# A change to a kernel

A Trainium2 kernel in Tile. Each change is traced through the code before it is run; then its result is given, and at the end why.

## The inputs

From the reference program:

~~~python
D_MODEL = 1024
BATCH = 1
SEQ = 512
DEPTH = 1
MIX_W = D_MODEL
ATT_HEADS = 8
QK_NOPE = 64
QK_ROPE = 32
V_HEAD = 64
ATT_W = ATT_HEADS * V_HEAD
Q_RANK = D_MODEL // 2
KV_RANK = D_MODEL // 4
ROPE_THETA = 10000.0
Q_BLOCK = 128
CONV_CH = MIX_W - ATT_W
CONV_GROUPS = 8
CONV_K = 31
IN_W = Q_RANK + KV_RANK + QK_ROPE + 2 * CONV_CH
PEER_HEADS = 8
PEER_NKEYS = 128
PEER_EXPERTS = PEER_NKEYS * PEER_NKEYS
PEER_TOPK = 16
PEER_DK = 128
PEER_DK_HALF = PEER_DK // 2
PEER_BLOCK = 128
PLE_DIM = 256
EPS = 1e-6
kernel_name = "hymba_mla_conformer_peer_layer"
_drawn_inputs = setup_inputs
def setup_inputs(seed: int = 0) -> dict:
    key = jax.random.key(seed)
    ks = jax.random.split(key, 32)
    f = jnp.float32
    def nrm(k, shape, scale):
        return jax.random.normal(k, shape, f) * scale
    def gain(k, shape):
        return 1.0 + 0.02 * jax.random.normal(k, shape, f)
    L = DEPTH
    x = jax.random.normal(ks[0], (BATCH, SEQ, D_MODEL), f)
    p = jax.random.normal(ks[1], (DEPTH, BATCH, SEQ, PLE_DIM), f)
    offs = jax.random.randint(ks[2], (BATCH, 1), 0, 1024, dtype=jnp.int32)
    positions = offs + jnp.arange(SEQ, dtype=jnp.int32)[None, :]
    return {
        "x": x,
        "p": p,
        "positions": positions,
        "attn_norm": gain(ks[3], (L, D_MODEL)),
        "w_in": nrm(ks[4], (L, D_MODEL, IN_W), D_MODEL ** -0.5),
        "q_norm": gain(ks[5], (L, Q_RANK)),
        "w_uq": nrm(ks[6], (L, Q_RANK, ATT_HEADS * (QK_NOPE + QK_ROPE)), Q_RANK ** -0.5),
        "kv_norm": gain(ks[7], (L, KV_RANK)),
        "w_ukv": nrm(ks[8], (L, KV_RANK, ATT_HEADS * (QK_NOPE + V_HEAD)), KV_RANK ** -0.5),
        "conv_w": nrm(ks[9], (L, CONV_K, CONV_CH), CONV_K ** -0.5),
        "conv_b": nrm(ks[10], (L, CONV_CH), 0.02),
        "conv_ln_g": gain(ks[11], (L, CONV_CH)),
        "conv_ln_b": nrm(ks[12], (L, CONV_CH), 0.02),
        "attn_out_norm": gain(ks[13], (L, ATT_W)),
        "conv_out_norm": gain(ks[14], (L, CONV_CH)),
        "w_out": nrm(ks[15], (L, MIX_W, D_MODEL), MIX_W ** -0.5),
        "ffn_norm": gain(ks[16], (L, D_MODEL)),
        "peer_wq": nrm(ks[17], (L, D_MODEL, PEER_HEADS * PEER_DK), D_MODEL ** -0.5),
        "peer_keys": nrm(ks[18], (L, PEER_HEADS, 2, PEER_NKEYS, PEER_DK_HALF), PEER_DK_HALF ** -0.5),
        "peer_u": nrm(ks[19], (L, PEER_EXPERTS, D_MODEL), D_MODEL ** -0.5),
        "peer_v": nrm(ks[20], (L, PEER_EXPERTS, D_MODEL), (PEER_HEADS ** -0.5)),
        "pl_norm": gain(ks[21], (L, D_MODEL)),
        "pl_gate_w": nrm(ks[22], (L, D_MODEL, D_MODEL), D_MODEL ** -0.5),
        "pl_gate_b": nrm(ks[23], (L, D_MODEL), 0.02),
        "pl_proj": nrm(ks[24], (L, PLE_DIM, D_MODEL), PLE_DIM ** -0.5),
        "final_norm": gain(ks[25], (D_MODEL,)),
    }
def setup_inputs(seed=0):
    import zlib
    import numpy as np
    out = dict(_drawn_inputs(seed))
    spreads = {}
    factors = {'q_norm': 3.568,
     'kv_norm': 2.769,
     'conv_ln_g': 8.748,
     'conv_ln_b': 9.706,
     'attn_out_norm': 11.121,
     'conv_out_norm': 11.647,
     'ffn_norm': 10.704,
     'pl_norm': 64.0,
     'pl_gate_b': 64.0,
     'final_norm': 7.875}
    for name, (base, spread) in spreads.items():
        noise = np.random.default_rng([zlib.crc32(name.encode()), seed]).standard_normal(out[name].shape)
        drawn = base * np.exp(spread * noise) if base else spread * noise
        out[name] = __import__('jax').numpy.asarray(drawn.astype(out[name].dtype))
    for name, factor in factors.items():
        out[name] = (out[name] * factor).astype(out[name].dtype)
    return out
~~~

## The kernel

This version passes the check below. Parts that the changes do not touch are left out, as marked.

~~~python
import math
from contextlib import ExitStack
import concourse.bass as bass
import concourse.tile as tile
from concourse import mybir
from concourse.masks import make_identity
from concourse._compat import with_exitstack
F32 = mybir.dt.float32
F32R = mybir.dt.float32r
BF16 = mybir.dt.bfloat16
F16 = mybir.dt.float16
I32 = mybir.dt.int32
# ... lines 13 to 16 left out
PSUM = bass.MemoryType.PSUM
DRAM = bass.MemoryType.DRAM
P = 128
T = 512
NT = T // P
D = 1024
KD = D // P
QR = 512
KVR = 256
RP = 32
CC = 512
INW = QR + KVR + RP + 2 * CC
NH = 8
DN = 64
DV = 64
DQ = DN + RP
CK = 31
NK = 128
TOPK = 16
NSL = NH * TOPK
PLE = 256
EPS = 1e-6
NCAND = 80
TD = 3 * P
TCH = 16
NTC = TD // TCH
GCH = 8
RING = 17
AHEAD = 2
RBUF = 3
WBUF = 4
EARLY = 66
SPILL = EARLY - 15
GSC = 32768.0
OCH = 8
OG_ACT = 2
GBUF = 4
# ... lines 54 to 61 stand in the diff
         0.10000000149011612, 0.05623413249850273, 0.03162277489900589,
         0.017782794311642647, 0.009999999776482582, 0.005623413249850273,
         0.003162277629598975, 0.0017782794311642647, 0.0010000000474974513,
         0.000562341301701963, 0.0003162277571391314, 0.00017782794020604342]
TWO_PI = [6.28125, 0.00193023681640625, 5.066394805908203e-06, 3.968374517882012e-09]
INV_2PI = 0.15915493667125702
HALF_PI = 1.5707963705062866
MAGIC = 12582912.0
PI_LIM = 3.1415925
PV = {"attn_norm": (0, 8), "q_norm": (8, 4), "kv_norm": (12, 2), "conv_w": (14, 124),
      "conv_b": (138, 4), "mix_norm": (142, 8), "ffn_norm": (150, 8), "pl_norm": (158, 8)}
NPV = 166
@with_exitstack
def hymba_layer(ctx, tc, x, xT, p_t, pos, pvec, conv_ln_g, conv_ln_b, w_in, w_uq, w_ukv, w_out,
                ffn_norm, peer_wq, keys_t, u_tab, u_t, v_tab, gate_w, gate_b, proj_w, final_norm, out):
    nc = tc.nc
    const = ctx.enter_context(tc.tile_pool(name="const", bufs=1))
    stat = ctx.enter_context(tc.tile_pool(name="stat", bufs=4))
    identf = const.tile([P, P], F32, name="identf")
    make_identity(nc, identf)
    identb = const.tile([P, P], BF16, name="identb")
    nc.vector.tensor_copy(identb, identf)
    maskb = const.tile([P, P], BF16, name="maskb")
    nc.gpsimd.memset(maskb, 0.0)
    nc.gpsimd.affine_select(out=maskb, in_=maskb, pattern=[[-1, P]], compare_op=ALU.is_ge,
                            fill=-1e30, base=0, channel_multiplier=1)
    mhalf = const.tile([P, 1], F32, name="mhalf")
    nc.vector.memset(mhalf, -0.5)
    pv = const.tile([P, NPV], F32, name="pv")
    nc.sync.dma_start(pv, pvec)
    pos_i = const.tile([P, NT], I32, name="pos_i")
    nc.sync.dma_start(pos_i, pos)
    def gain(name, k):
        o, n = PV[name]
        return pv[:, o + k:o + k + 1]
    def rsqrt_mean(ss, n, name):
        v = stat.tile([P, 1], F32, name=name + "_v", tag="rs_v")
        nc.vector.tensor_scalar(v, ss, 1.0 / n, EPS, op0=ALU.mult, op1=ALU.add)
        r = stat.tile([P, 1], F32, name=name + "_r", tag=name)
        nc.gpsimd.tensor_tensor(r, v, mhalf, op=ALU.pow)
        return r
    def sumsq(src, width, junk_pool, name):
        ss = stat.tile([P, 1], F32, name=name, tag="ss")
        junk = junk_pool.tile([P, D], BF16, name="junk", tag="junk", bufs=1)
        nc.scalar.activation(junk[:, :width], src, AF.Square, accum_out=ss)
        return ss
    def split_hi(hi, src, g=None):
        if g is None:
            nc.scalar.activation(hi, src, AF.Copy)
        else:
            nc.scalar.activation(hi, src, AF.Copy, scale=g)
    def split_lo(lo, src, hi, g=None):
        nc.vector.scalar_tensor_tensor(lo, src, 1.0 if g is None else g, hi.bitcast(F32),
                                       op0=ALU.mult, op1=ALU.subtract)
    def split(hi, lo, src, g=None):
        split_hi(hi, src, g)
        split_lo(lo, src, hi, g)
    def mm3(ps, lh, ll, rh, rl, first, last):
        nc.tensor.matmul(ps, lh, rh, start=first, stop=False)
        nc.tensor.matmul(ps, lh, rl, start=False, stop=False)
        nc.tensor.matmul(ps, ll, rh, start=False, stop=last)
    mixp = ctx.enter_context(tc.tile_pool(name="mixp", bufs=1))
    wst = ctx.enter_context(tc.tile_pool(name="wst", bufs=RBUF))
    def rows(w, k, c0, c1):
        return w[k * P:(k + 2) * P, c0:c1].rearrange("(i p) n -> p i n", p=P)
    def wpair(srcs, n, gains):
        r = wst.tile([P, 2, 512], F32, name="wr2", tag="wr")
        hi = wst.tile([P, 2, 512], F32R, name="wh2", tag="wh", bufs=WBUF)
        lo = wst.tile([P, 2, 512], F32R, name="wl2", tag="wl", bufs=WBUF)
        o = 0
        for src in srcs:
            w = src.shape[-1]
            nc.sync.dma_start(r[:, :, o:o + w], src)
            o += w
        if gains is None:
            split(hi[:, :, :n], lo[:, :, :n], r[:, :, :n])
        else:
# ... lines 139 to 146 stand in the diff
            return psp.tile([P, 512], F32, name="bank", tag="bank")
        def bank4():
# ... lines 149 to 268 stand in the diff
            else:
                s = tmp.tile([P, NH, RP], F32, name="rsrc", tag="rsrc")
                s = s[:, :heads]
                nc.vector.tensor_scalar(s, src, scale, None, op0=ALU.mult)
            cb = cos_t[:, t:t + 1, :].to_broadcast([P, heads, 16])
            sb = sin_t[:, t:t + 1, :].to_broadcast([P, heads, 16])
            m = tmp.tile([P, NH, 16], F32, name="rm", tag="rm")
            m = m[:, :heads]
            m2 = tmp.tile([P, NH, 16], F32, name="rm2", tag="rm2")
            m2 = m2[:, :heads]
            x1, x2 = s[:, :, 0:16], s[:, :, 16:32]
            nc.vector.tensor_tensor(dst[:, :, 0:16], x1, cb, op=ALU.mult)
            nc.vector.tensor_tensor(m, x2, sb, op=ALU.mult)
            nc.vector.tensor_tensor(dst[:, :, 16:32], x2, cb, op=ALU.mult)
            nc.vector.tensor_tensor(m2, x1, sb, op=ALU.mult)
            nc.vector.tensor_tensor(dst[:, :, 0:16], dst[:, :, 0:16], m, op=ALU.subtract)
            nc.vector.tensor_tensor(dst[:, :, 16:32], dst[:, :, 16:32], m2, op=ALU.add)
        def tr_heads(src, h0, dst, t):
            pt = bank4()
            for j in range(4):
                nc.tensor.transpose(pt[:DQ, j], src[:, j], identf)
            nc.scalar.activation(dst[:DQ, h0:h0 + 4, t * P:(t + 1) * P], pt[:DQ], AF.Copy)
        kT = mid.tile([P, NH, T], F32, name="kT", tag="xh")
        vhl = mid.tile([P, NT, NH, 2, DV], F32R, name="vhl")
# ... lines 293 to 322 stand in the diff
        def tr_split(src, hi, lo, t):
            pt = bank4()
            for c in range(4):
                nc.tensor.transpose(pt[:, c], src[:, c * P:(c + 1) * P], identf)
            split(hi[:, :, t * P:(t + 1) * P], lo[:, :, t * P:(t + 1) * P], pt)
        lng = mid.tile([P, CC], F32, name="lng")
        lnb = mid.tile([P, CC], F32, name="lnb")
        nc.sync.dma_start(lng, conv_ln_g.partition_broadcast(P))
        nc.sync.dma_start(lnb, conv_ln_b.partition_broadcast(P))
        def conv_branch(t):
            ct = bank4()
            for c in range(4):
                nc.tensor.transpose(ct[:, c], cacc[:, c, t * P:(t + 1) * P], identf)
            cf = ct.rearrange("p a b -> p (a b)")
            bs = stat.tile([P, 6], F32, name="bs", tag="bs")
            nc.vector.bn_stats(bs, cf)
            ba = stat.tile([P, 2], F32, name="ba", tag="ba")
# ... lines 340 to 350 stand in the diff
            rc = rsqrt_mean(sumsq(cn, CC, tmp, "ssc"), 4 * CC, "rc")
            yield
            nc.vector.tensor_scalar(cn, cn, rc, 0.5, op0=ALU.mult, op1=ALU.mult)
            yield
            tr_split(cn, mixh[:, 4:8], mixl[:, 4:8], t)
        atts = {}
        def att_scores(t, h):
            nk = (t + 1) * P
            sp = bank()
            nc.tensor.matmul(sp[:, :nk], qT[:DQ, h, t * P:(t + 1) * P], kT[:DQ, h, :nk], start=True, stop=False)
            nc.tensor.matmul(sp[:, t * P:nk], identb, maskb, start=False, stop=True)
            mx = stat.tile([P, 1], F32, name="mx", tag="mx")
            nc.vector.tensor_reduce(mx, sp[:, :nk], axis=AX.X, op=ALU.max)
            nc.vector.tensor_scalar(mx, mx, -scale, None, op0=ALU.mult)
            pr = tmp.tile([P, 512], F32, name="prob", tag="f512", bufs=4)
            sm = stat.tile([P, 1], F32, name="sm", tag="sm")
            nc.scalar.activation(pr[:, :nk], sp[:, :nk], AF.Exp, bias=mx, scale=scale, accum_out=sm)
            rs = stat.tile([P, 1], F32, name="rs", tag="rs", bufs=6)
            nc.vector.reciprocal(rs, sm)
            return pr, rs
        def att_transpose(t, h, pr):
            pt = bank4()
            for j in range(t + 1):
                nc.tensor.transpose(pt[:, j], pr[:, j * P:(j + 1) * P], identf)
            ph = tmp.tile([P, 4, P], F32R, name="ph", tag="ph", bufs=3)
            pl = tmp.tile([P, 4, P], F32R, name="pl", tag="pl", bufs=3)
# ... lines 377 to 384 stand in the diff
                nc.tensor.matmul(av.rearrange("p a d -> p (a d)"), ph[:, j],
                                 vhl[:, j, h].rearrange("p a d -> p (a d)"), start=j == 0, stop=False)
                nc.tensor.matmul(av[:, 0], pl[:, j], vhl[:, j, h, 0], start=False, stop=j == t)
            nc.scalar.activation(att[:, h], av[:, 0], AF.Copy, scale=rs)
            nc.vector.scalar_tensor_tensor(att[:, h], av[:, 1], rs, att[:, h], op0=ALU.mult, op1=ALU.add)
            if h == NH - 1:
# ... lines 391 to 423 stand in the diff
    xnl = mixp.tile([P, KD, T], F32R, name="xnl", tag="mixl")
    dense = ExitStack()
    ps_a = dense.enter_context(tc.tile_pool(name="ps_a", bufs=2, space=PSUM))
    s8 = ExitStack()
    s8p = s8.enter_context(tc.tile_pool(name="s8p", bufs=4, side="right"))
    sc = [s8p.tile([P, 2 * NH, NK], F32, name=f"sc{t}", tag="s8") for t in range(NT)]
    with ExitStack() as fs:
        ps_mm = fs.enter_context(tc.tile_pool(name="ps_mm", bufs=4, space=PSUM))
        ps_tr = fs.enter_context(tc.tile_pool(name="ps_tr", bufs=2, space=PSUM))
        tmp = fs.enter_context(tc.tile_pool(name="tmp", bufs=2))
        mid = fs.enter_context(tc.tile_pool(name="mid", bufs=1))
        h1 = [acc0] + [mid.tile([P, D], F32, name=f"h1_{t}") for t in range(1, NT)]
        for t in range(NT):
            nc.sync.dma_start(h1[t], x[t * P:(t + 1) * P, :])
        for n in range(2):
            cs = slice(n * 512, (n + 1) * 512)
            ps = [ps_mm.tile([P, 512], F32, name="ops", tag="mm") for _ in range(NT)]
            for k2 in range(0, KD, 2):
                hi, lo = wpair([rows(w_out, k2, n * 512, n * 512 + 512)], 512,
                               [gain("mix_norm", k) for k in (k2, k2 + 1)])
                for i in range(2):
                    k = k2 + i
                    for t in range(NT):
                        mm3(ps[t], mixh[:, k, t * P:(t + 1) * P], mixl[:, k, t * P:(t + 1) * P], hi[:, i], lo[:, i],
# ... lines 448 to 471 stand in the diff
            if t:
                nc.sync.dma_start(hd[t], h1[t])
            rf = rsqrt_mean(sumsq(h1[t], D, tmp, "ssf"), D, "rf")
            xt = tmp.tile([P, D], F32, name="xt", tag="xt") if t else xn0
            nc.vector.scalar_tensor_tensor(xt, h1[t], rf, fng, op0=ALU.mult, op1=ALU.mult)
            for g in range(2):
                pt = ps_tr.tile([P, 4, P], F32, name="ttr", tag="tr")
                for c in range(4):
                    nc.tensor.transpose(pt[:, c], xt[:, (g * 4 + c) * P:(g * 4 + c + 1) * P], identf)
                split(xnh[:, g * 4:g * 4 + 4, t * P:(t + 1) * P], xnl[:, g * 4:g * 4 + 4, t * P:(t + 1) * P], pt)
        for g in range(2):
            kraw = mid.tile([P, 4, 2 * NK], F32, name="kraw", tag="kraw")
            nc.vector.memset(kraw, 0.0)
            nc.sync.dma_start(kraw[0:64, :, 0:NK], keys_t[0][:, g * 4:g * 4 + 4])
            nc.sync.dma_start(kraw[64:128, :, NK:], keys_t[1][:, g * 4:g * 4 + 4])
            kbh = mid.tile([P, 4, 2 * NK], F32R, name="kbh", tag="kbh")
            kbl = mid.tile([P, 4, 2 * NK], F32R, name="kbl", tag="kbl")
            split(kbh, kbl, kraw)
            qTh = mid.tile([P, 4, T], F32R, name="pqh", tag="pqh")
            qTl = mid.tile([P, 4, T], F32R, name="pql", tag="pql")
            ps = [ps_mm.tile([P, 512], F32, name="qps", tag="mm") for _ in range(4)]
            for k2 in range(0, KD, 2):
                hi, lo = wpair([rows(peer_wq, k2, g * 512, g * 512 + 512)], 512, None)
                for i in range(2):
                    k = k2 + i
                    for j in range(4):
                        mm3(ps[j], hi[:, i, j * P:(j + 1) * P], lo[:, i, j * P:(j + 1) * P], xnh[:, k], xnl[:, k],
                            k == 0, k == KD - 1)
            for j in range(4):
                split(qTh[:, j], qTl[:, j], ps[j])
            for t in (1, 2, 3, 0):
                for j in range(0, 4, 2):
                    h = g * 4 + j
                    ps = ps_mm.tile([P, 512], F32, name="sps", tag="mm")
                    for i in range(2):
                        mm3(ps[:, i * 256:(i + 1) * 256], qTh[:, j + i, t * P:(t + 1) * P],
                            qTl[:, j + i, t * P:(t + 1) * P], kbh[:, j + i], kbl[:, j + i], True, True)
                    nc.scalar.activation(sc[t][:, 2 * h:2 * h + 4].rearrange("p a n -> p (a n)"), ps, AF.Copy)
    acts = {}
    actp = dense.enter_context(tc.tile_pool(name="actp", bufs=RING))
    ready = {}
    def stage(key, src, shape):
        r = wst.tile(shape, F32, name="tr", tag="wr")
        nc.sync.dma_start(r, src)
        hi = wst.tile(shape, F32R, name="th", tag="wh", bufs=WBUF)
        lo = wst.tile(shape, F32R, name="tl", tag="wl", bufs=WBUF)
# ... lines 518 to 522 left out
    def dense_act(e):
        hi, lo = ready.pop(("A", e))
        ps = ps_a.tile([P, TD], F32, name="aps", tag="a")
# ... lines 526 to 533 left out
    gat = dense.enter_context(tc.tile_pool(name="gat", bufs=GBUF))
    gact = gat.tile([P, NSL], F32, name="gact", bufs=1)
    def gathered():
        for s in range(NSL):
# ... lines 538 to 540 left out
            junk = gat.tile([P, D], BF16, name="gj", tag="gj", bufs=1)
# ... lines 542 to 554 left out
    with ExitStack() as fs:
        ps_g = fs.enter_context(tc.tile_pool(name="ps_g", bufs=4, space=PSUM))
        ps_tr = fs.enter_context(tc.tile_pool(name="ps_tr", bufs=2, space=PSUM))
        tmp = fs.enter_context(tc.tile_pool(name="tmp", bufs=1))
        ohp = fs.enter_context(tc.tile_pool(name="ohp", bufs=2))
        mid = fs.enter_context(tc.tile_pool(name="mid", bufs=1))
# ... lines 561 to 563 left out
        def topk(t):
# ... lines 565 to 640 left out
            pt = ps_tr.tile([P, 4, P], F32, name="str", tag="tr")
# ... lines 642 to 653 left out
            for c in range(P // TCH):
                stg = s8p.tile([P, NK, TCH], F32, name="stg", tag="s8")
                for c0 in range(0, TCH, OCH):
                    cs = slice(c * TCH + c0, c * TCH + c0 + OCH)
# ... lines 658 to 665 left out
                    for q in range(OG_ACT):
                        nc.scalar.activation(og[:, 0, :, q], o2[:, :, q], AF.Copy,
                                             scale=gs[:, cs.start + q:cs.start + q + 1])
# ... lines 669 to 671 left out
                    for q in range(0, OCH, 4):
# ... lines 673 to 676 left out
                        nc.scalar.activation(stg[:, :, c0 + q:c0 + q + 4].rearrange("p n t -> p t n"), gp, AF.Copy,
                                             scale=1.0 / GSC)
# ... lines 679 to 697 left out
        for _ in rt:
            pass
    s8.close()
    with ExitStack() as fs:
# ... lines 702 to 726 left out
        def dense_out(e, first, last):
            hi, lo = ready.pop(("V", e))
            ch, cl = ready.pop(("C", e))
            for b in range(3):
                bs = slice(b * P, (b + 1) * P)
                for n in range(2):
                    cs = slice(n * 512, (n + 1) * 512)
# ... lines 734 to 745 left out
        units = []
# ... lines 747 to 751 left out
        def prep(u):
            kind, i = u
# ... lines 754 to 761 left out
        for j, (kind, i) in enumerate(units):
# ... lines 763 to 770 left out
        for _ in gu:
# ... lines 772 to 779 left out
        def head(t, pool, tag):
# ... lines 781 to 783 left out
            for g in range(2):
                pt = pool.tile([P, 512], F32, name="hst", tag=tag).rearrange("p (a b) -> p a b", a=4)
# ... lines 786 to 791 left out
        def gate_mm(ps, t, k, w):
            hi, lo = w[k // 2]
# ... lines 794 to 803 left out
        for b in range(3):
            for n in range(2):
                cs = slice(n * 512, (n + 1) * 512)
                nc.vector.tensor_tensor(hrow[b + 1][:, cs], vps[b][n], hrow[b + 1][:, cs], op=ALU.add)
        vst.close()
        with ExitStack() as ts:
            ps_t = ts.enter_context(tc.tile_pool(name="ps_t", bufs=6, space=PSUM))
# ... lines 811 to 817 left out
            def finish(t, n, ps):
                cs = slice(n * 512, (n + 1) * 512)
# ... lines 820 to 841 left out
            for t in range(1, NT):
                pl = ps_t.tile([P, 512], F32, name="gpl", tag="t")
# ... lines 844 to 847 left out
def kernel(x, p, positions, attn_norm, w_in, q_norm, w_uq, kv_norm, w_ukv, conv_w, conv_b, conv_ln_g,
# ... lines 849 to 875 left out
    for name, v in ins.items():
        a = A(v)
        arrays["in_" + name] = a
        args.append(nc.dram_tensor("in_" + name, a.shape, mybir.dt.from_np(a.dtype), kind="ExternalInput").ap())
    args.append(nc.dram_tensor("out_y", (T, D), F32, kind="ExternalOutput").ap())
# ... lines 881 to 884 left out
~~~

## The check

Each version is built for the chip and then run in the instruction-level simulator with its race detector on. The run must end, and the outputs must be finite and agree with the reference within bounds. A version can fail by a data race, a semaphore race, a deadlock, NaN or inf, wrong values, a read of memory that it has not written, or a refusal by the build. The simulator fills memory that was never written with NaN and refuses most reads of bytes that still belong to an earlier tile. Tile gives a tile its slot at its first write; tiles of one tag take their slots in the order in which the code first writes them, while other ready work may be reordered; a deadlock over slots is found when the kernel is built.

## Change 1, to the kernel above

~~~diff
--- before.py
+++ after.py
@@ -54,8 +54,12 @@
 G_EARLY = 40
 G_FROM = 20
 N_ROUTE = 231
-CONV_PE = (3,)
-LN_AT = 6
+CONV_PE = (1,)
+TAPS = (9, 7, 7, 0)
+FILL = (2.5, 2.0, 1.5, 1.0)
+LAG_T = 2
+LAG_V = 3
+LN_AT = 24
 W_PAIR = 4.3
 W_SOLO = 1.9
 FREQS = [1.0, 0.5623413324356079, 0.3162277638912201, 0.17782793939113617,
@@ -139,8 +143,11 @@
             for i in range(2):
                 split(hi[:, i, :n], lo[:, i, :n], r[:, i, :n], gains[i])
         return hi, lo
+    dram = ctx.enter_context(tc.tile_pool(name="dram", bufs=1, space=DRAM))
+    ppd = dram.tile([NT, P, D], F32, name="ppd")
     with ExitStack() as fs:
-        psp = fs.enter_context(tc.tile_pool(name="psp", bufs=8, space=PSUM))
+        psp = fs.enter_context(tc.tile_pool(name="psp", bufs=7, space=PSUM))
+        psc = fs.enter_context(tc.tile_pool(name="psc", bufs=1, space=PSUM))
         tmp = fs.enter_context(tc.tile_pool(name="tmp", bufs=2))
         mid = fs.enter_context(tc.tile_pool(name="mid", bufs=1))
         def bank():
@@ -149,120 +156,142 @@
             return bank().rearrange("p (a b) -> p a b", a=4)
         xh = mid.tile([P, KD, T], F32R, name="xh", tag="xh")
         xl = mid.tile([P, KD, T], F32R, name="xl", tag="xl")
+        rx = []
         def load_x(k):
             r = wst.tile([P, 2, 512], F32, name="xraw", tag="wr")
             nc.sync.dma_start(r, rows(xT, k, 0, T))
             for i in range(2):
                 split(xh[:, k + i], xl[:, k + i], r[:, i])
-        rx = []
-        def x_stats():
-            for t in range(NT):
-                xr = tmp.tile([P, D], F32, name="xr", tag="xr", bufs=1)
-                nc.sync.dma_start(xr, x[t * P:(t + 1) * P, :])
-                rx.append(rsqrt_mean(sumsq(xr, D, tmp, f"ssx{t}"), D, f"rx{t}"))
-        def project(w, kn, spans, gname, ah, al, consume, before=None):
+        def x_stats(t):
+            xr = wst.tile([P, D], F32, name="xr", tag="wr")
+            nc.sync.dma_start(xr, x[t * P:(t + 1) * P, :])
+            rx.append(rsqrt_mean(sumsq(xr, D, tmp, f"ssx{t}"), D, f"rx{t}"))
+        waiting = []
+        def flush():
+            while waiting:
+                waiting.pop(0)()
+        def project(w, spans, gname, consume, before=None, after=None):
             n = sum(b - a for a, b in spans)
             ps = [bank() for _ in range(NT)]
-            for k2 in range(0, kn, 2):
+            for k2 in range(0, KD, 2):
                 if before:
                     before(k2)
                 hi, lo = wpair([rows(w, k2, a, b) for a, b in spans], n, [gain(gname, k2), gain(gname, k2 + 1)])
                 for i in range(2):
                     k = k2 + i
                     for t in range(NT):
-                        mm3(ps[t][:, :n], ah[:, k, t * P:(t + 1) * P], al[:, k, t * P:(t + 1) * P],
-                            hi[:, i, :n], lo[:, i, :n], k == 0, k == kn - 1)
-            if before:
-                x_stats()
+                        mm3(ps[t][:, :n], xh[:, k, t * P:(t + 1) * P], xl[:, k, t * P:(t + 1) * P],
+                            hi[:, i, :n], lo[:, i, :n], k == 0, k == KD - 1)
+                flush()
+                if after:
+                    after(k2)
             for t in range(NT):
-                consume(t, ps[t][:, :n])
+                waiting.append(consume(t, ps[t][:, :n]))
+        sin_t = mid.tile([P, NT, 16], F32, name="sin_t")
+        cos_t = mid.tile([P, NT, 16], F32, name="cos_t")
+        def rotary_tables():
+            pos_f = mid.tile([P, NT], F32, name="pos_f")
+            nc.vector.tensor_copy(pos_f, pos_i)
+            ang = mid.tile([P, NT, 16], F32, name="ang")
+            for i in range(16):
+                nc.vector.tensor_scalar(ang[:, :, i], pos_f, FREQS[i], None, op0=ALU.mult)
+            for dst, shift in ((sin_t, 0.0), (cos_t, 0.25)):
+                kt = mid.tile([P, NT, 16], F32, name="kt")
+                nc.vector.tensor_scalar(kt, ang, INV_2PI, shift, op0=ALU.mult, op1=ALU.add)
+                nc.vector.tensor_scalar(kt, kt, MAGIC, None, op0=ALU.add)
+                nc.vector.tensor_scalar(kt, kt, MAGIC, None, op0=ALU.subtract)
+                red = mid.tile([P, NT, 16], F32, name="red")
+                src = ang
+                for c in TWO_PI:
+                    nc.vector.scalar_tensor_tensor(red, kt, -c, src, op0=ALU.mult, op1=ALU.add)
+                    src = red
+                if shift:
+                    nc.vector.tensor_scalar(red, red, HALF_PI, None, op0=ALU.add)
+                nc.vector.tensor_scalar(red, red, PI_LIM, -PI_LIM, op0=ALU.min, op1=ALU.max)
+                nc.scalar.activation(dst, red, AF.Sin)
         yT = mid.tile([P, 4, CK - 1 + T], F32, name="yT")
         nc.vector.memset(yT[:, :, :CK - 1], 0.0)
         def use_glu(half):
             def use(t, ps):
-                y = tmp.tile([P, 256], F32, name="y", tag="y")
+                y = tmp.tile([P, 256], F32, name="y", tag="y", bufs=4)
                 nc.scalar.activation(y, ps[:, 256:], AF.Sigmoid, scale=rx[t])
                 nc.vector.scalar_tensor_tensor(y, ps[:, :256], rx[t], y, op0=ALU.mult, op1=ALU.mult)
-                pt = bank4()
-                for c in range(2):
-                    nc.tensor.transpose(pt[:, c], y[:, c * P:(c + 1) * P], identf)
-                nc.scalar.activation(yT[:, 2 * half:2 * half + 2, CK - 1 + t * P:CK - 1 + (t + 1) * P],
-                                     pt[:, :2], AF.Copy)
+                def turn():
+                    pt = bank4()
+                    for c in range(2):
+                        nc.tensor.transpose(pt[:, c], y[:, c * P:(c + 1) * P], identf)
+                    nc.scalar.activation(yT[:, 2 * half:2 * half + 2, CK - 1 + t * P:CK - 1 + (t + 1) * P],
+                                         pt[:, :2], AF.Copy)
+                return turn
             return use
-        A0 = QR + KVR + RP
-        for half in (1, 0):
-            c0 = half * 256
-            project(w_in, KD, [(A0 + c0, A0 + c0 + 256), (A0 + CC + c0, A0 + CC + c0 + 256)], "attn_norm",
-                    xh, xl, use_glu(half), before=load_x if half else None)
-        sin_t = mid.tile([P, NT, 16], F32, name="sin_t")
-        cos_t = mid.tile([P, NT, 16], F32, name="cos_t")
-        pos_f = mid.tile([P, NT], F32, name="pos_f")
-        nc.vector.tensor_copy(pos_f, pos_i)
-        ang = mid.tile([P, NT, 16], F32, name="ang")
-        for i in range(16):
-            nc.vector.tensor_scalar(ang[:, :, i], pos_f, FREQS[i], None, op0=ALU.mult)
-        for dst, shift in ((sin_t, 0.0), (cos_t, 0.25)):
-            kt = mid.tile([P, NT, 16], F32, name="kt")
-            nc.vector.tensor_scalar(kt, ang, INV_2PI, shift, op0=ALU.mult, op1=ALU.add)
-            nc.vector.tensor_scalar(kt, kt, MAGIC, None, op0=ALU.add)
-            nc.vector.tensor_scalar(kt, kt, MAGIC, None, op0=ALU.subtract)
-            red = mid.tile([P, NT, 16], F32, name="red")
-            src = ang
-            for c in TWO_PI:
-                nc.vector.scalar_tensor_tensor(red, kt, -c, src, op0=ALU.mult, op1=ALU.add)
-                src = red
-            if shift:
-                nc.vector.tensor_scalar(red, red, HALF_PI, None, op0=ALU.add)
-            nc.vector.tensor_scalar(red, red, PI_LIM, -PI_LIM, op0=ALU.min, op1=ALU.max)
-            nc.scalar.activation(dst, red, AF.Sin)
+        cacc = mid.tile([P, 4, T], F32, name="cacc")
+        def tap(c, j):
+            o = PV["conv_w"][0] + c * CK + j
+            return pv[:, o:o + 1]
+        def conv_dve():
+            for pair in ((2, 3), (0, 1)):
+                for j in range(CK):
+                    for c in pair:
+                        if c in CONV_PE:
+                            continue
+                        if j == 0:
+                            nc.vector.tensor_scalar(cacc[:, c], yT[:, c, 0:T], tap(c, 0), gain("conv_b", c),
+                                                    op0=ALU.mult, op1=ALU.add)
+                        else:
+                            nc.vector.scalar_tensor_tensor(cacc[:, c], yT[:, c, j:j + T], tap(c, j), cacc[:, c],
+                                                           op0=ALU.mult, op1=ALU.add)
+                        yield
+        def conv_pe():
+            for c in CONV_PE:
+                yh = mid.tile([P, CK - 1 + T], F32R, name="yh", tag="yh")
+                yl = mid.tile([P, CK - 1 + T], F32R, name="yl", tag="yl")
+                split(yh, yl, yT[:, c])
+                ps = psc.tile([P, T], F32, name="cps", tag="cps")
+                for j in range(CK):
+                    dh = tmp.tile([P, P], F32R, name="dh", tag="dh", bufs=3)
+                    dl = tmp.tile([P, P], F32R, name="dl", tag="dl", bufs=3)
+                    split(dh, dl, identf, tap(c, j))
+                    mm3(ps, dh, dl, yh[:, j:j + T], yl[:, j:j + T], j == 0, j == CK - 1)
+                    yield 0.64
+                nc.scalar.activation(cacc[:, c], ps, AF.Identity, bias=gain("conv_b", c))
+        conv = conv_dve()
+        def taps(n):
+            for _ in range(n):
+                next(conv, None)
         kpe = mid.tile([P, NT, RP], F32, name="kpe")
         rq, rkv = {}, {}
         lath = mixp.tile([P, KD, T], F32R, name="lath", tag="mixh")
         latl = mixp.tile([P, KD, T], F32R, name="latl", tag="mixl")
         def use_kv(t, ps):
-            kvf = tmp.tile([P, KVR], F32, name="kvf", tag="y")
+            kvf = tmp.tile([P, KVR], F32, name="kvf", tag="y", bufs=4)
             nc.scalar.activation(kvf, ps[:, :KVR], AF.Copy, scale=rx[t])
             nc.vector.tensor_scalar(kpe[:, t], ps[:, KVR:], rx[t], None, op0=ALU.mult)
-            rkv[t] = rsqrt_mean(sumsq(kvf, KVR, tmp, "sskv"), KVR, f"rkv{t}")
-            pt = bank4()
-            for c in range(2):
-                nc.tensor.transpose(pt[:, c], kvf[:, c * P:(c + 1) * P], identf)
-            split(lath[:, 4:6, t * P:(t + 1) * P], latl[:, 4:6, t * P:(t + 1) * P], pt[:, :2])
+            def turn():
+                rkv[t] = rsqrt_mean(sumsq(kvf, KVR, tmp, "sskv"), KVR, f"rkv{t}")
+                pt = bank4()
+                for c in range(2):
+                    nc.tensor.transpose(pt[:, c], kvf[:, c * P:(c + 1) * P], identf)
+                split(lath[:, 4:6, t * P:(t + 1) * P], latl[:, 4:6, t * P:(t + 1) * P], pt[:, :2])
+            return turn
         def use_q(t, ps):
             qf = tmp.tile([P, QR], F32, name="qf", tag="f512", bufs=4)
             nc.scalar.activation(qf, ps, AF.Copy, scale=rx[t])
-            rq[t] = rsqrt_mean(sumsq(qf, QR, tmp, "ssq"), QR, f"rq{t}")
-            pt = bank4()
-            for c in range(4):
-                nc.tensor.transpose(pt[:, c], qf[:, c * P:(c + 1) * P], identf)
-            split(lath[:, 0:4, t * P:(t + 1) * P], latl[:, 0:4, t * P:(t + 1) * P], pt)
-        project(w_in, KD, [(QR, QR + KVR + RP)], "attn_norm", xh, xl, use_kv)
-        project(w_in, KD, [(0, QR)], "attn_norm", xh, xl, use_q)
-        cacc = mid.tile([P, 4, T], F32, name="cacc")
-        def tap(c, j):
-            o = PV["conv_w"][0] + c * CK + j
-            return pv[:, o:o + 1]
-        for c in CONV_PE:
-            yh = mid.tile([P, CK - 1 + T], F32R, name="yh", tag="yh")
-            yl = mid.tile([P, CK - 1 + T], F32R, name="yl", tag="yl")
-            split(yh, yl, yT[:, c])
-            ps = bank()
-            for j in range(CK):
-                dh = tmp.tile([P, P], F32R, name="dh", tag="dh", bufs=3)
-                dl = tmp.tile([P, P], F32R, name="dl", tag="dl", bufs=3)
-                split(dh, dl, identf, tap(c, j))
-                mm3(ps, dh, dl, yh[:, j:j + T], yl[:, j:j + T], j == 0, j == CK - 1)
-            nc.scalar.activation(cacc[:, c], ps, AF.Identity, bias=gain("conv_b", c))
-        for j in range(CK):
-            for c in range(4):
-                if c in CONV_PE:
-                    continue
-                if j == 0:
-                    nc.vector.tensor_scalar(cacc[:, c], yT[:, c, 0:T], tap(c, 0), gain("conv_b", c),
-                                            op0=ALU.mult, op1=ALU.add)
-                else:
-                    nc.vector.scalar_tensor_tensor(cacc[:, c], yT[:, c, j:j + T], tap(c, j), cacc[:, c],
-                                                   op0=ALU.mult, op1=ALU.add)
+            def turn():
+                rq[t] = rsqrt_mean(sumsq(qf, QR, tmp, "ssq"), QR, f"rq{t}")
+                pt = bank4()
+                for c in range(4):
+                    nc.tensor.transpose(pt[:, c], qf[:, c * P:(c + 1) * P], identf)
+                split(lath[:, 0:4, t * P:(t + 1) * P], latl[:, 0:4, t * P:(t + 1) * P], pt)
+            return turn
+        A0 = QR + KVR + RP
+        def glu_spans(half):
+            c0 = A0 + half * 256
+            return [(c0, c0 + 256), (c0 + CC, c0 + CC + 256)]
+        project(w_in, glu_spans(1), "attn_norm", use_glu(1), before=load_x, after=lambda k: x_stats(k // 2))
+        rotary_tables()
+        project(w_in, glu_spans(0), "attn_norm", use_glu(0), after=lambda k: taps(TAPS[0]))
+        project(w_in, [(QR, QR + KVR + RP)], "attn_norm", use_kv, after=lambda k: taps(TAPS[1]))
+        project(w_in, [(0, QR)], "attn_norm", use_q, after=lambda k: taps(TAPS[2]))
         def rotate(dst, src, scale, t, heads):
             if scale is None:
                 s = src
@@ -293,30 +322,42 @@
         kro = mid.tile([P, NT, RP], F32, name="kro")
         for t in range(NT):
             rotate(kro[:, t:t + 1], kpe[:, t:t + 1], None, t, 1)
-        def use_ukv(c):
-            def use(t, ps):
-                kf = tmp.tile([P, 4, DQ], F32, name="kf", tag="kf")
-                nc.vector.tensor_copy(kf[:, :, DN:], kro[:, t:t + 1].to_broadcast([P, 4, RP]))
-                pr = ps.rearrange("p (h d) -> p h d", h=4)
-                nc.scalar.activation(kf[:, :, :DN], pr[:, :, :DN], AF.Copy, scale=rkv[t])
-                vh = vhl[:, t, c * 4:c * 4 + 4, 0]
-                nc.scalar.activation(vh, pr[:, :, DN:], AF.Copy, scale=rkv[t])
-                nc.vector.scalar_tensor_tensor(vhl[:, t, c * 4:c * 4 + 4, 1], pr[:, :, DN:], rkv[t],
-                                               vh.bitcast(F32), op0=ALU.mult, op1=ALU.subtract)
-                tr_heads(kf, c * 4, kT, t)
-            return use
         qT = mid.tile([P, NH, T], F32, name="qT", tag="xl")
-        def use_uq(c):
-            def use(t, ps):
-                qs = tmp.tile([P, 4, DQ], F32, name="qs", tag="kf")
-                pr = ps.rearrange("p (h d) -> p h d", h=4)
-                nc.scalar.activation(qs[:, :, :DN], pr[:, :, :DN], AF.Copy, scale=rq[t])
-                rotate(qs[:, :, DN:], pr[:, :, DN:], rq[t], t, 4)
-                tr_heads(qs, c * 4, qT, t)
-            return use
-        for c in range(2):
-            project(w_ukv, 2, [(c * 512, c * 512 + 512)], "kv_norm", lath[:, 4:6], latl[:, 4:6], use_ukv(c))
-            project(w_uq, 4, [(c * 384, c * 384 + 384)], "q_norm", lath, latl, use_uq(c))
+        def use_ukv(c, t, ps):
+            kf = tmp.tile([P, 4, DQ], F32, name="kf", tag="kf")
+            nc.vector.tensor_copy(kf[:, :, DN:], kro[:, t:t + 1].to_broadcast([P, 4, RP]))
+            pr = ps.rearrange("p (h d) -> p h d", h=4)
+            nc.scalar.activation(kf[:, :, :DN], pr[:, :, :DN], AF.Copy, scale=rkv[t])
+            vh = vhl[:, t, c * 4:c * 4 + 4, 0]
+            nc.scalar.activation(vh, pr[:, :, DN:], AF.Copy, scale=rkv[t])
+            nc.vector.scalar_tensor_tensor(vhl[:, t, c * 4:c * 4 + 4, 1], pr[:, :, DN:], rkv[t],
+                                           vh.bitcast(F32), op0=ALU.mult, op1=ALU.subtract)
+            return lambda: tr_heads(kf, c * 4, kT, t)
+        def use_uq(c, t, ps):
+            qs = tmp.tile([P, 4, DQ], F32, name="qs", tag="kf")
+            pr = ps.rearrange("p (h d) -> p h d", h=4)
+            nc.scalar.activation(qs[:, :, :DN], pr[:, :, :DN], AF.Copy, scale=rq[t])
+            rotate(qs[:, :, DN:], pr[:, :, DN:], rq[t], t, 4)
+            return lambda: tr_heads(qs, c * 4, qT, t)
+        made = set()
+        def units(c):
+            for kind, w, kn, n, gname, ko, use in (("kv", w_ukv, 2, 512, "kv_norm", 4, use_ukv),
+                                                   ("q", w_uq, 4, 384, "q_norm", 0, use_uq)):
+                ws = [wpair([rows(w, k, c * n, c * n + n)], n, [gain(gname, k), gain(gname, k + 1)])
+                      for k in range(0, kn, 2)]
+                for t in range(NT):
+                    ps = bank()[:, :n]
+                    for k in range(kn):
+                        hi, lo = ws[k // 2]
+                        mm3(ps, lath[:, ko + k, t * P:(t + 1) * P], latl[:, ko + k, t * P:(t + 1) * P],
+                            hi[:, k % 2, :n], lo[:, k % 2, :n], k == 0, k == kn - 1)
+                    turn = use(c, t, ps)
+                    flush()
+                    waiting.append(turn)
+                    if t == NT - 1 and kind == "q":
+                        flush()
+                    made.add((kind, c, t))
+                    yield kn * n * 3 / 2400
         mixh = mixp.tile([P, KD, T], F32R, name="mixh", tag="mixh")
         mixl = mixp.tile([P, KD, T], F32R, name="mixl", tag="mixl")
         scale = DQ ** -0.5
@@ -340,11 +381,11 @@
             nc.vector.bn_aggr(ba, bs)
             rl = rsqrt_mean(ba[:, 1:2], 1, "rl")
             yield
-            cn = tmp.tile([P, CC], F32, name="cn", tag="cn")
+            cn = tmp.tile([P, CC], F32, name="cn", tag="cn", bufs=3)
             nc.vector.tensor_scalar(cn, cf, ba[:, 0:1], rl, op0=ALU.subtract, op1=ALU.mult)
             nc.vector.tensor_tensor(cn, cn, lng, op=ALU.mult)
             nc.vector.tensor_tensor(cn, cn, lnb, op=ALU.add)
-            th = tmp.tile([P, CC], F32, name="th", tag="th", bufs=1)
+            th = tmp.tile([P, CC], F32, name="th", tag="junk", bufs=1)
             nc.scalar.activation(th, cn, AF.Tanh, scale=0.5)
             yield
             nc.vector.scalar_tensor_tensor(cn, th, 1.0, cn, op0=ALU.add, op1=ALU.mult)
@@ -377,8 +418,8 @@
             split(ph[:, :t + 1], pl[:, :t + 1], pt[:, :t + 1])
             return ph, pl
         def att_values(t, h, ph, pl, rs):
-            if h == 0:
-                atts[t] = tmp.tile([P, NH, DV], F32, name="att", tag="att")
+            if t not in atts:
+                atts[t] = tmp.tile([P, NH, DV], F32, name="att", tag="att", bufs=4)
             att = atts[t]
             av = bank()[:, :2 * DV].rearrange("p (a d) -> p a d", a=2)
             for j in range(t + 1):
@@ -391,33 +432,66 @@
                 af = att.rearrange("p h d -> p (h d)")
                 ra = rsqrt_mean(sumsq(af, CC, tmp, "ssa"), CC, "ra")
                 nc.vector.tensor_scalar(af, af, ra, None, op0=ALU.mult)
-        items = [(t, h) for t in range(NT) for h in range(NH)]
+        def embedding():
+            pth, ptl = wpair([rows(p_t, 0, 0, T)], T, None)
+            for n in range(2):
+                hi, lo = wpair([rows(proj_w, 0, n * 512, n * 512 + 512)], 512, None)
+                for t in range(NT):
+                    ps = bank()
+                    for k in range(2):
+                        mm3(ps, pth[:, k, t * P:(t + 1) * P], ptl[:, k, t * P:(t + 1) * P], hi[:, k], lo[:, k],
+                            k == 0, k == 1)
+                    po = tmp.tile([P, 512], F32, name="po", tag="cn", bufs=3)
+                    nc.scalar.activation(po, ps, AF.Copy)
+                    nc.sync.dma_start(ppd[t, :, n * 512:n * 512 + 512], po)
+                    yield 1.28
+        def filler():
+            yield from units(0)
+            yield from units(1)
+            yield from conv_pe()
+            yield from embedding()
+        fill = filler()
+        items = [(t, h) for c in range(2) for t in range(NT) for h in range(c * 4, c * 4 + 4)]
         n_it = len(items)
         soft, tran = {}, {}
-        branch = [g for g in map(conv_branch, range(NT))]
+        branch = [conv_branch(t) for t in range(NT)]
+        credit = 0.0
         for s in range(n_it + 7):
             if s < n_it:
-                soft[s] = att_scores(*items[s])
-            if 0 <= s - 2 < n_it:
-                tran[s - 2] = att_transpose(*items[s - 2], soft[s - 2][0])
-            if 0 <= s - 3 < n_it:
-                i = s - 3
+                t, h = items[s]
+                while ("q", h // 4, t) not in made:
+                    next(fill)
+                soft[s] = att_scores(t, h)
+            if 0 <= s - LAG_T < n_it:
+                tran[s - LAG_T] = att_transpose(*items[s - LAG_T], soft[s - LAG_T][0])
+            credit += FILL[items[s][0]] if s < n_it else 0.0
+            while credit > 0:
+                w = next(fill, None)
+                if w is None:
+                    break
+                credit -= w
+            taps(TAPS[3])
+            if 0 <= s - LAG_V < n_it:
+                i = s - LAG_V
                 att_values(*items[i], *tran.pop(i), soft.pop(i)[1])
+            if s == LN_AT:
+                for _ in fill:
+                    pass
+                for _ in conv:
+                    pass
             if s >= LN_AT:
                 i = (s - LN_AT) // 5
                 if i < NT:
                     next(branch[i], None)
-            if 0 <= s - 6 < n_it and items[s - 6][1] == NH - 1:
-                t = items[s - 6][0]
+            if 0 <= s - LAG_V - 3 < n_it and items[s - LAG_V - 3][1] == NH - 1:
+                t = items[s - LAG_V - 3][0]
                 tr_split(atts.pop(t).rearrange("p h d -> p (h d)"), mixh[:, 0:4], mixl[:, 0:4], t)
     hpool = ctx.enter_context(tc.tile_pool(name="hpool", bufs=1))
-    dram = ctx.enter_context(tc.tile_pool(name="dram", bufs=1, space=DRAM))
     acc0 = hpool.tile([P, D], F32, name="acc0")
     xn0 = hpool.tile([P, D], F32, name="xn0")
     hd = dram.tile([NT, P, D], F32, name="hd")
     gd = dram.tile([NTC, P, NK, TCH], F32, name="gd")
     ad = dram.tile([SPILL, P, TD], F32, name="ad")
-    ppd = dram.tile([NT, P, D], F32, name="ppd")
     pidx = hpool.tile([P, NSL], I32, name="pidx")
     pg0 = hpool.tile([P, NSL], F32, name="pg0")
     xnh = mixp.tile([P, KD, T], F32R, name="xnh", tag="mixh")
@@ -448,24 +522,6 @@
                             k == 0, k == KD - 1)
             for t in range(NT):
                 nc.vector.tensor_tensor(h1[t][:, cs], ps[t], h1[t][:, cs], op=ALU.add)
-        ph = mid.tile([P, 2, T], F32R, name="pTh", tag="pqh")
-        pl = mid.tile([P, 2, T], F32R, name="pTl", tag="pql")
-        pr = mid.tile([P, 2, T], F32, name="pTr", tag="kraw")
-        for k in range(2):
-            nc.sync.dma_start(pr[:, k], p_t[k * P:(k + 1) * P, :])
-        split(ph, pl, pr)
-        for n in range(2):
-            cs = slice(n * 512, (n + 1) * 512)
-            ps = [ps_mm.tile([P, 512], F32, name="pps", tag="mm") for _ in range(NT)]
-            hi, lo = wpair([rows(proj_w, 0, n * 512, n * 512 + 512)], 512, None)
-            for k in range(2):
-                for t in range(NT):
-                    mm3(ps[t], ph[:, k, t * P:(t + 1) * P], pl[:, k, t * P:(t + 1) * P], hi[:, k], lo[:, k],
-                        k == 0, k == 1)
-            for t in range(NT):
-                po = tmp.tile([P, 512], F32, name="po", tag="po")
-                nc.scalar.activation(po, ps[t], AF.Copy)
-                nc.sync.dma_start(ppd[t, :, cs], po)
         fng = mid.tile([P, D], F32, name="fng")
         nc.sync.dma_start(fng, ffn_norm.partition_broadcast(P))
         for t in range(NT):
~~~

### Trace

1. Hunks, in order.
 - Constants: `CONV_PE` 3→1, new `TAPS`, `FILL`, `LAG_T`, `LAG_V`; `LN_AT` 6→24.
 - Pools: `dram` and `ppd` made earlier; `psp` goes from 8 to 7 banks, and `psc` takes 1.
 - Projections: `project` defers its transposes through `waiting`/`flush`; `xr` moves to tag `wr`; the `y` tag gets 4 slots; the convolution becomes generators `conv_dve` and `conv_pe`.
 - Up-projections: generator `units(c)` with set `made`; turns write `kT` (tag `xh`) and `qT` (tag `xl`).
 - Conv branch: `cn` gets 3 slots; `th` moves to tag `junk`.
 - `att` gets 4 slots, created by `if t not in atts`.
 - Main loop: new item order, filler, drain at `LN_AT`; `embedding` writes `ppd`.
 - Late: the old `ppd` block and the late `dram` pool are removed.

2. Space. PSUM is 7 + 1 = 8 banks, which is all that the Trainium skill's PSUM page gives per partition. SBUF in `tmp`, per partition: `y` +2 KiB, `cn` +2, `att` +4, `th` −2 (it shares the 2 KiB `junk` slot), `xr` −4. The net is +2 KiB. The full total cannot be formed with lines left out, and the growth is small. `xr` as `[P, D]` F32 is 4 KiB, the same as `[P, 2, 512]` F32.

3. Are `rx[t]` written before use? `after=lambda k: x_stats(k // 2)` runs at k2 = 0, 2, 4, 6, giving t = 0..3, all appended before `waiting.append(consume(t, ...))`. Closed by that order in `project`.

4. Deferred GLU turns against convolution reads. Glu(1) turns are flushed in the next `project` at k2 = 0, by `flush()` before `after(k2)`. `taps(9)` then reads `yT` channels 2 and 3, already written. Over that project 36 taps are emitted; the kv project adds 7 each, so 62 (all of channels 2 and 3) is passed at its fourth call (64). Channel 0 starts there, and glu(0) turns were flushed at that project's k2 = 0. `conv_pe` reads channel 1 later still. These reads follow their writes.

5. Latents. The use_kv turns flush in the q projection at k2 = 0, so `lath[:, 4:6]` and `rkv` exist before `units(0)`. The use_q turns remain in `waiting`; the first kv unit reads only `lath[:, 4:6]`, then `flush()` writes `lath[:, 0:4]` and `rq`. The q units come after four kv units. The order holds.

6. Do the turns of `units` finish before scores read `kT` and `qT`? The code per unit is `turn = use(c, t, ps)`, `flush()`, `waiting.append(turn)`, then `if t == NT - 1 and kind == "q": flush()`, then `made.add((kind, c, t))`. The write of `qT` is in the returned lambda, `tr_heads(qs, c * 4, qT, t)`.
 Run s = 0, item (0, 0): `while ("q", h // 4, t) not in made: next(fill)`.
 - Units kv t = 0..3 are emitted; after kv t = 3 its turn is still waiting.
 - Unit q t = 0: matmuls, `qs` filled, `flush()` runs the kv t = 3 turn, then the q t = 0 turn is appended. t is 0, so the second flush is skipped. `("q", 0, 0)` goes into `made`, and the generator yields.
 The while loop stops. The next statement is `att_scores(0, 0)`, with `nc.tensor.matmul(sp[:, :nk], qT[:DQ, h, ...], kT[:DQ, h, :nk], ...)`.

7. Does anything between write `qT`? The only writer is `tr_heads`, through that lambda, and the lambda is still in `waiting`. The next flush is in unit q t = 1, reached only by `next(fill, None)` after `credit += FILL[0]`, which follows `att_scores`. So the first access to `qT` in the program is a read, and Tile derives dependencies from code order, so no wait on the later write can cover it. `kT` is complete for this half. The `qT` bytes are tag `xl`, one slot, last holding `xl` of x. The read is of data never written under that tile.

8. A middle trip. At s = 0 the credit is 2.5. A q unit costs 4 × 384 × 3 / 2400 = 1.92, so q t = 1 and q t = 2 are emitted, leaving −1.34; the flushes write `qT` for t = 0 and then t = 1. Item s = 4 is (1, 0), and later filler has already flushed what it needs. The first trip is the certain fault, independent of scheduling.

9. Last trips: does every conv branch complete? `n_it` is 2 × 4 × 4 = 32, so `range(n_it + 7)` gives s = 0..38. With `LN_AT = 24`, `(s - LN_AT) // 5` is 0 for 24–28, 1 for 29–33, 2 for 34–38. i = 3 would need s = 39. A branch has four yields, so the fifth `next` runs its `tr_split`; branches 0 to 2 finish at 28, 33, 38. `branch[3]` is never advanced, and the hunk runs straight on to `hpool`, so nothing drives it afterwards.

10. Consequence of step 9. `mixh[:, 4:8]` and `mixl[:, 4:8]` at columns 384–511 have no writer. The output projection reads `mixh[:, k, t * P:(t + 1) * P]` for k up to 7 and t = 3. Those tiles share tags `mixh` and `mixl` with `lath` and `latl`, so those bytes are the older tile's or never written. This is a second fault of the same kind, later in the run.

11. Slot cycles. `lath` must be released before `mixh` is first written. All units drain at s = 24 through `for _ in fill`; the first `tr_split` is at s = 25 (item 19 is (0, 7), and 19 + 6 = 25). `th` in tag `junk` may be live when `sumsq(af, ...)` asks for the slot, but the reader of `th` needs only `th` and `cn`, so it can proceed and release the slot. `kf` has at most two live tiles because the previous turn flushes after each `use`. `att` has four live tiles in four slots. `prob` lives from s to s + 2, within four slots. No cycle shows.

12. `ppd` is now written in `embedding`, drained by s = 24; `dram` is made before use. `po` is on tag `cn` with three slots and ends before the branches begin. The convolution accumulation sits in its own `psc` bank, so no other group's start flag touches it.

13. Weighing. Two reads lack their writes: `qT` at the very first score matmul, certain in code order, and the fourth conv branch's part of `mixh`/`mixl`, certain by the loop count. The first is met earlier. Both are reads of unwritten or earlier-tile memory. A builder stop over `qT`'s slot is conceivable, since its slot comes at first write, but no printed line shows that. The forecast is a refused or unwritten read.

Verdict before the run: it reads memory that it has not written, or goes out of bounds (chance of passing: 2 in 100).

### Result

The version read memory that it had not written, or went out of bounds.

~~~text
RuntimeError: Attempt to read data for sbuf tensor qT_999 (id: 142) accessed memory that's potentially conflicting with
  - xl_101 (line 158, id: 13)
~~~

## Trying a fix

Steps 6 and 7 found this fault: the refused read of `qT_999` (id 142) is that score matmul's, and `xl_101` (line 158, id 13) is the older tile under tag `xl`. The repair emits pending turns before scoring; step 9's unfinished `branch[3]` is mended too.

~~~diff
--- before.py
+++ after.py
@@ -457,9 +457,10 @@
         branch = [conv_branch(t) for t in range(NT)]
         credit = 0.0
-        for s in range(n_it + 7):
+        for s in range(max(n_it + 7, LN_AT + 5 * NT)):
             if s < n_it:
                 t, h = items[s]
                 while ("q", h // 4, t) not in made:
                     next(fill)
+                flush()
                 soft[s] = att_scores(t, h)
             if 0 <= s - LAG_T < n_it:
~~~

`flush()` now emits the `tr_heads` write of `qT` before each score that needs it, so program order gives the dependency. The loop reaches s = 43, giving `branch[3]` its five calls at 39 to 43; other stages are guarded there. No tag is added, and the failing version already got past the build. The remaining risk is the shared `junk` slot, and values or races that the early stop hid. Chance of passing: 84 in 100.

The patched version passed the check.

The run confirms that both lines together pass; neither line was tested alone, and the patched version was not run on a chip. The patch cures the fault, and no other place is left to mend. It gives up a little deferral: `flush()` before every score also emits turns that the score does not need, such as the q t = 2 turn at s = 1.

## Why change 1 failed

Tile takes dependencies in the order in which the code issues its instructions, so it cannot make a read wait for a write traced after it. In the kernel before the change, `use_uq` called `tr_heads` at once, and the `for c in range(2)` loop of `project` calls ended before any score. On a chip the score would use leftovers of `xl`, so the harm is real (not run).

The trace in hindsight. Steps 6 and 7 decided it. The result settles step 13's doubt about a builder stop: the kernel was built and stopped at the read. One reason in step 11 is wrong: by the credits the last unit of `units(1)` is issued at s = 7, not by the drain at s = 24. Its conclusion about `lath` and `mixh` stands.

The second fault, in steps 9 and 10, holds by count: the last s is 38, and (38 − 24) // 5 is 2. No run met it, since the first fault ended the run and the patched version mends both. No deciding step rested on left-out lines.

To carry over. When a change defers writes into a queue and gates readers by a "made" set, check for every read, beginning with the first trip, that its write has left the queue before the read is issued. Adding the key only after the write, or emptying the queue before the read, ensures this. Also count whether a loop that advances generators drives each of them to its end.
